# A change to a kernel

A Trainium2 kernel in Tile for eight cores. Each change is traced through the code before it is run; then its result is given, and at the end why.

## The inputs

From the reference program:

~~~python
D_MODEL = 1024
BATCH = 1
SEQ = 128
DEPTH = 4
DEC_BATCH = 1
DEC_SEQ = 512
PAST_LEN = 128
GRID_W = 64
N_MIXERS = 3
N_HEADS = 16
N_KV_HEADS = 4
HEAD_DIM = D_MODEL // N_HEADS
Q_PER_KV = N_HEADS // N_KV_HEADS
QKV_DIM = (N_HEADS + 2 * N_KV_HEADS) * HEAD_DIM
WINDOW = 128
BLOCK = 128
ROPE_THETA = 10000.0
POOL_WINDOWS = (2, 4, 8, 16)
N_POOL_GROUPS = 4
POOL_GROUP_DIM = D_MODEL // N_POOL_GROUPS
N_FFT_GROUPS = 4
FFT_GROUP_DIM = D_MODEL // N_FFT_GROUPS
D_FF = ((8 * D_MODEL // 3 + 127) // 128) * 128
CONV_W = 3
EPS = 1e-6
NEG_INF = -1e30
N_ATTN_LAYERS = (DEPTH + 2) // 3
N_POOL_LAYERS = (DEPTH + 1) // 3
N_FFT_LAYERS = DEPTH // 3
kernel_name = 'hybrid_diffusion_prefix_trunk_step'
_drawn_inputs = setup_float32
def setup_float32(seed: int = 0) -> dict:
    key = jax.random.key(0)
    ks = jax.random.split(key, 24)
    def nrm(k, shape, scale=1.0):
        return jax.random.normal(k, shape, jnp.float32) * scale
    cache_shape = (DEC_BATCH, N_ATTN_LAYERS, PAST_LEN, N_KV_HEADS, HEAD_DIM)
    return {
        'x_prompt': nrm(ks[0], (BATCH, SEQ, D_MODEL)),
        'x_sample': nrm(ks[1], (DEC_BATCH, DEC_SEQ, D_MODEL)),
        'cache_k': nrm(ks[2], cache_shape),
        'cache_v': nrm(ks[3], cache_shape),
        'c': nrm(ks[4], (DEC_BATCH, D_MODEL)),
        'c_ctx': nrm(ks[5], (D_MODEL,)),
        'norm_mix': 1.0 + nrm(ks[6], (DEPTH, D_MODEL), 0.1),
        'norm_ffn': 1.0 + nrm(ks[7], (DEPTH, D_MODEL), 0.1),
        'ada_w': nrm(ks[8], (DEPTH, D_MODEL, 6 * D_MODEL), 0.5 * D_MODEL ** -0.5),
        'ada_b': nrm(ks[9], (DEPTH, 6 * D_MODEL), 0.02),
        'attn_w_qkv': nrm(ks[10], (N_ATTN_LAYERS, D_MODEL, QKV_DIM), D_MODEL ** -0.5),
        'attn_q_norm': 1.0 + nrm(ks[11], (N_ATTN_LAYERS, HEAD_DIM), 0.1),
        'attn_k_norm': 1.0 + nrm(ks[12], (N_ATTN_LAYERS, HEAD_DIM), 0.1),
        'attn_sink': nrm(ks[13], (N_ATTN_LAYERS, N_HEADS)),
        'attn_w_o': nrm(ks[14], (N_ATTN_LAYERS, N_HEADS * HEAD_DIM, D_MODEL), (N_HEADS * HEAD_DIM) ** -0.5),
        'pool_w': nrm(ks[15], (N_POOL_LAYERS, N_POOL_GROUPS, POOL_GROUP_DIM, POOL_GROUP_DIM), POOL_GROUP_DIM ** -0.5),
        'pool_scale': 1.0 + nrm(ks[16], (N_POOL_LAYERS, D_MODEL), 0.1),
        'fnet_w': nrm(ks[17], (N_FFT_LAYERS, D_MODEL, D_MODEL), D_MODEL ** -0.5),
        'ffn_w_in': nrm(ks[18], (DEPTH, D_MODEL, 2 * D_FF), D_MODEL ** -0.5),
        'ffn_conv_w': nrm(ks[19], (DEPTH, CONV_W, 2 * D_FF), CONV_W ** -0.5),
        'ffn_conv_b': nrm(ks[20], (DEPTH, 2 * D_FF), 0.02),
        'ffn_w_out': nrm(ks[21], (DEPTH, D_FF, D_MODEL), D_FF ** -0.5),
    }
def setup_float32(seed=0):
    import zlib
    import numpy as np
    out = dict(_drawn_inputs(seed))
    spreads = {}
    factors = {'cache_k': 3.174, 'attn_q_norm': 8.0, 'attn_sink': 8.0, 'ffn_conv_b': 5.079}
    for name, (base, spread) in spreads.items():
        noise = np.random.default_rng([zlib.crc32(name.encode()), seed]).standard_normal(out[name].shape)
        drawn = base * np.exp(spread * noise) if base else spread * noise
        out[name] = __import__('jax').numpy.asarray(drawn.astype(out[name].dtype))
    for name, factor in factors.items():
        out[name] = (out[name] * factor).astype(out[name].dtype)
    return out
def setup_inputs():
    return {k: jnp.asarray(v).astype(jnp.bfloat16) for k, v in setup_float32(0).items()}
~~~

## The kernel

This version passes the check below. Parts that the changes do not touch are left out, as marked.

~~~python
import math
import numpy as np
import ml_dtypes
from concourse import mybir, bass
M8 = ("core_a", "core_b", "hbm")
ALU = mybir.AluOpType
ACT = mybir.ActivationFunctionType
AX = mybir.AxisListType
BF = mybir.dt.bfloat16
F32 = mybir.dt.float32
I32 = mybir.dt.int32
EPS = 1e-6
P = 128
CH = [(256, 0), (256, 0), (128, 1)]
KIND = [0, 1, 2, 0]
def input_shard_spec():
    return {
        "x_prompt": (None, None, M8),
        "x_sample": (None, None, M8),
        "norm_mix": (None, M8),
        "norm_ffn": (None, M8),
        "ada_w": (None, None, M8),
# ... lines 23 to 29 left out
def _bf(a):
    return np.ascontiguousarray(np.asarray(a, np.float32).astype(ml_dtypes.bfloat16))
def _tables():
# ... lines 33 to 45 left out
    rope = np.tile(np.stack([cos, sin], 0).reshape(2, 4, 128, 1, 64), (1, 1, 1, 3, 1))
    t["rope"] = _bf(rope.transpose(2, 0, 1, 3, 4).reshape(128, 2, 768))
    def pool(L, win):
        lo = win // 2
        hi = win - lo - 1
        m = np.zeros((L, L), np.float64)
        for o in range(L):
            s, e = max(o - lo, 0), min(o + hi + 1, L)
            m[s:e, o] = 1.0 / (e - s)
            m[o, o] -= 1.0
        return m
# ... lines 57 to 67 left out
    def dft(L, s):
        a = 2 * np.pi * ((np.arange(L)[:, None] * np.arange(L)[None, :]) % L) / L
        return np.cos(a) * s, np.sin(a) * s
# ... lines 71 to 80 left out
def kernel(tc, ins, outs):
    nc = tc.nc
    V, S, G, T, SP = nc.vector, nc.scalar, nc.gpsimd, nc.tensor, nc.sync
# ... lines 84 to 90 left out
    with st:
# ... lines 92 to 97 left out
        def ps(shape, dt, tag, bufs):
            return pp.tile(shape, dt, name="ps_" + tag, tag=tag, bufs=bufs)
        def after(inst, mark):
            if mark is not None:
                tc.add_manual_dep(inst.ins, mark.ins.name, mybir.DependencyInfo(mybir.DependencyClass.Sync, mybir.DependencyReason.DATA), reason="pace loads")
        def load(out, in_, mark=None):
            after(SP.dma_start(out=out, in_=in_), mark)
        ident = cp.tile([P, P], BF, name="ident")
        rows = cp.tile([64, P], BF, name="rows")
        scr = cp.tile([P, 8], F32, name="scr")
# ... lines 108 to 116 left out
        def load_ada(l, mark=None):
            t = wp.tile([P, 8, 768], BF, name="adaw", tag="adaw", bufs=1)
            src = ins["ada_w"][l].rearrange("(k p) c -> p k c", p=P)
            w = 4 if l else 2
            for h in range(0, 8, w):
                load(t[:, h:h + w], src[:, h:h + w], mark)
            adaw[l] = t
        load_ada(0)
        xin = cp.tile([P, 5, P], BF, name="xin")
# ... lines 126 to 129 left out
        def load_qkv(j, mark=None):
            t = wq1 if j == 1 else cp.tile([P, 8, 256], BF, name=f"wqkv{j}")
            src = ins["attn_w_qkv"][j].rearrange("(k p) c -> p k c", p=P)
            load(t[:, :, 0:128], src[:, :, bass.ds(pid * 128, 128)], mark)
            load(t[:, :, 128:192], src[:, :, bass.ds((pid // 2) * 64 + 1024, 64)], mark)
            load(t[:, :, 192:256], src[:, :, bass.ds((pid // 2) * 64 + 1280, 64)], mark)
            wqkv[j] = t
        def load_wo(j, mark=None):
            t = cp.tile([P, 8, P], BF, name=f"wo{j}")
            load(t[:], ins["attn_w_o"][j].rearrange("(k p) c -> p k c", p=P), mark)
            wo[j] = t
        load_qkv(0)
        masks = cp.tile([P, 2, P], BF, name="masks")
        wq1 = cp.tile([P, 8, 256], BF, name="wqkv1")
        rope = wq1[:].rearrange("p k c -> p (k c)")[:, 0:1536].rearrange("p (a f) -> p a f", a=2)
        identf = cp.tile([P, P], F32, name="identf")
        sink = cp.tile([P, 2, 16], BF, name="sink")
        gqk = cp.tile([P, 2, 2, 64], BF, name="gqk")
        ckin = cp.tile([P, 2, 2, 64], BF, name="ckin")
        cv = cp.tile([P, 2, 64], BF, name="cv")
        cw = cp.tile([32, 384], BF, name="cw")
        V.memset(cw[:], 0.0)
        def load_rope(mark):
            load(rope, tabs["rope"][:, :, :], mark)
            load(gqk[:, :, 0, :], ins["attn_q_norm"].rearrange("j d -> (j d)").partition_broadcast(P).rearrange("p (j d) -> p j d", j=2), mark)
            load(gqk[:, :, 1, :], ins["attn_k_norm"].rearrange("j d -> (j d)").partition_broadcast(P).rearrange("p (j d) -> p j d", j=2), mark)
        def load_small(mark):
            load(masks[:], tabs["masks"][:, :, :], mark)
            load(sink[:], ins["attn_sink"].rearrange("j h -> (j h)").partition_broadcast(P).rearrange("p (j h) -> p j h", j=2), mark)
            for j in range(2):
                for d in range(2):
                    load(ckin[:, j, d, :].unsqueeze(1), ins["cache_k"][0, j][:, bass.ds(pid // 2, 1), :], mark)
                load(cv[:, j, :].unsqueeze(1), ins["cache_v"][0, j][:, bass.ds(pid // 2, 1), :], mark)
            load(identf[:], tabs["identf"][:, :], mark)
        def load_conv(mark):
            for h in range(2):
                load(cw[12 * h:12 * h + 12, 0:352], ins["ffn_conv_w"].rearrange("l t c -> (l t) c")[:, bass.ds(pid * 352 + 2816 * h, 352)], mark)
                load(cw[24 + 4 * h:28 + 4 * h, 0:352], ins["ffn_conv_b"][:, bass.ds(pid * 352 + 2816 * h, 352)], mark)
        win, wout = {}, {}
        winb = [cp.tile([P, 8, 2, 384], BF, name=f"win{i}") for i in range(2)]
# ... lines 170 to 172 left out
        def q_win(l):
            a = winb[l % 2]
            src = ins["ffn_w_in"][l].rearrange("(k p) c -> p k c", p=P)
            for h in range(2):
                for k in range(0, 8, 2):
                    ldq.append(lambda mark, h=h, k=k: load(a[:, k:k + 2, h, 0:352], src[:, k:k + 2, bass.ds(pid * 352 + 2816 * h, 352)], mark))
            win[l] = a
        def q_wout(l):
            b = wp.tile([P, 3, 1024], BF, name="wout", tag="wout")
            for k in range(3):
                n = P if k < 2 else 96
                ldq.append(lambda mark, k=k, n=n: load(b[0:n, k, :], ins["ffn_w_out"][l][k * P:k * P + n], mark))
            wout[l] = b
        def q_ada(l):
            t = wp.tile([P, 8, 768], BF, name="adaw", tag="adaw", bufs=1)
            src = ins["ada_w"][l].rearrange("(k p) c -> p k c", p=P)
            for h in range(0, 8, 2):
                ldq.append(lambda mark, h=h: load(t[:, h:h + 2], src[:, h:h + 2], mark))
            adaw[l] = t
        def pace(mark, n=1):
            for f in ldq[:n]:
                f(mark)
            del ldq[:n]
        pw = cp.tile([P, 2, P], BF, name="pw")
        onehot = cp.tile([P, 8], F32, name="onehot")
        pm = cp.tile([P, 2048 + 128], BF, name="pm")
        Wp = cp.tile([P, 8, P], BF, name="Wp")
        def load_pool(mark):
            load(pw[:], ins["pool_w"][0, 0].rearrange("(k p) c -> p k c", p=P), mark)
            load(onehot[:], tabs["onehot"][bass.ds(pid * 128, 128), :], mark)
            load(pm[:], tabs["pm"][bass.ds(pid * 128, 128), :], mark)
        def prep_pool():
            for k in range(8):
                G.tensor_scalar(out=Wp[:, k, :], in0=pw[:, k % 2, :], scalar1=onehot[:, k:k + 1], scalar2=None, op0=ALU.mult)
        fw = cp.tile([P, 8, P], BF, name="fw")
        dftD = cp.tile([P, 2, 2, 256], BF, name="dftD")
        dftL = cp.tile([P, 4096 + 256], BF, name="dftL")
        def load_fft(mark):
            load(fw[:], ins["fnet_w"][0].rearrange("(k p) c -> p k c", p=P), mark)
            load(dftD[:].rearrange("p a b c -> p (a b c)"), tabs["dftD"][:, :], mark)
        def q_fft():
            ldq.append(lambda mark: load(dftL[:, 0:2048], tabs["dftL"][:, 0:2048], mark))
            ldq.append(lambda mark: load(dftL[:, 2048:], tabs["dftL"][:, 2048:], mark))
        ones = cp.tile([P, 1], BF, name="ones")
        V.memset(ones[:], 1.0 / 1024)
        onesb = cp.tile([P, P], BF, name="onesb")
        V.memset(onesb[:], 1.0)
        NT = [n // P for n, _ in CH]
        WID = [n + 2 * (n // P) for n, _ in CH]
        Hb = [[cp.tile([P, 8, WID[c] // 2], F32, name=f"H{g}_{c}") for c in range(3)] for g in range(2)]
        Ob = [cp.tile([P, 8, CH[c][0]], BF, name=f"O{c}") for c in range(3)]
        Zb = [cp.tile([P, 8, CH[c][0]], BF, name=f"Z{c}") for c in range(3)]
        Mb = cp.tile([P, 4, 8, 12], F32, name="Mb")
        KV = [cp.tile([P, 8, 128], BF, name="KV")] * 2
# ... lines 227 to 230 left out
        def bcast(dst, src, **kw):
            s = cc.sems[sem_i[0]]
            sem_i[0] += 1
            inc = cc.remote_dma_broadcast_einops(dst, src, remote_sem=s, **kw)
            cc.wait_inc(s, inc, acquire=[dst])
            return cc.last_trigger
        pt = ps([P, 64], BF, "tp", 1)
        T.transpose(pt[:, 0:49], rows[0:49, :], ident[0:49, 0:49])
        cols = cp.tile([P, 64], F32, name="cols")
        V.tensor_copy(cols[:, 0:49], pt[:, 0:49])
        csil = cp.tile([P, 8, 2], BF, name="csil")
# ... lines 242 to 244 left out
        trig = {}
        def ada(l):
            ms = sp.tile([P, 6, 2], F32, name="ms", tag="ms")
            for h in range(2):
                pa = ps([P, 6, 2], F32, "mm", 3)
                for t in range(6):
                    for k in range(4):
                        T.matmul(pa[:, t, :], lhsT=adaw[l][:, 4 * h + k, t * P:(t + 1) * P], rhs=csil[:, 4 * h + k, :], start=(k == 0), stop=(k == 3))
                trig["ms", l] = V.tensor_tensor(out=ms[:], in0=pa[:], in1=(ms[:] if h else adab[:, l, :].unsqueeze(2).broadcast_to([P, 6, 2])), op=ALU.add)
            trig[l] = bcast(Mb[:, l], ms[:].rearrange("p t c -> p (t c)"), repeat="R p f -> S p R f")
            yield
        def ada_own(l):
            mv = Mb[:, l].rearrange("p r (t c) -> p (r t) c", c=2).rearrange("p (m j) c -> p m j c", m=6)
            o = cp.tile([P, 6, 2], F32, name=f"own{l}")
            V.tensor_copy(o[:].unsqueeze(2), mv[:, :, bass.ds(pidv, 1), :])
            gs = cp.tile([P, 2, 2], F32, name=f"gs{l}")
            for w in range(2):
                V.scalar_tensor_tensor(out=gs[:, w, :], in0=o[:, 3 * w + 1, :], scalar=1.0, in1=cols[:, 40 + 4 * w + l:41 + 4 * w + l].broadcast_to([P, 2]), op0=ALU.add, op1=ALU.mult)
            sh = cp.tile([P, 2, 8, 2], BF, name=f"sh{l}")
            own[l] = (o, gs, sh)
        def ada_shift(l):
            mv = Mb[:, l].rearrange("p r (t c) -> p (r t) c", c=2).rearrange("p (m j) c -> p m j c", m=6)
            V.tensor_copy(own[l][2][:], mv[:, 0::3, :, :])
        for _ in ada(0):
            pass
        xc = [cp.tile([P, n], F32, name=f"x{c}") for c, (n, _) in enumerate(CH)]
        load_rope(trig["ms", 0])
        sq0 = []
        pq0 = ps([P, 8], F32, "sc", 4)
        for c in range(3):
            for i in range(NT[c]):
                t = 2 * c + i
                pt = ps([P, P], BF, "mm", 3)
                T.transpose(pt[:], xin[:, t, :], ident[:])
                (V.tensor_copy if i == 0 else S.copy)(xc[c][:, i * P:(i + 1) * P], pt[:])
            sq = kp.tile([P, CH[c][0]], BF, name=f"sq{c}", tag=f"sq{c}")
            S.activation(out=sq[:], in_=xc[c][:], func=ACT.Square)
            sq0.append(sq)
        for c in range(3):
            for i in range(NT[c]):
                T.matmul(pq0[:, 2 * c + i:2 * c + i + 1], lhsT=sq0[c][:, i * P:(i + 1) * P], rhs=ones[:], start=True, stop=True)
        gq8 = cp.tile([P, 2, 192], BF, name="gq8")
        cg = cp.tile([P, 2, 4, 192], BF, name="cg")
        sg_ = cp.tile([P, 2, 4, 192], BF, name="sg_")
        def prep_rope(j, V=V):
            g3 = gq8[:, j, :].rearrange("p (h d) -> p h d", h=3)
            V.tensor_copy(g3[:, 0:2, :], gqk[:, j, 0, :].unsqueeze(1).broadcast_to([P, 2, 64]))
            V.tensor_scalar(out=g3[:, 2, :], in0=gqk[:, j, 1, :], scalar1=8.0, scalar2=None, op0=ALU.mult)
            g4 = gq8[:, j, :].rearrange("p (g s e) -> p g s e", s=2, e=16)
            gw = sp.tile([P, 192], BF, name="gw", tag="gw")
            w4 = gw[:].rearrange("p (g s e) -> p g s e", s=2, e=16)
            for s_ in range(2):
                V.tensor_copy(w4[:, :, s_, :], g4[:, :, 1 - s_, :])
            V.tensor_tensor(out=cg[:, j], in0=rope[:, 0].rearrange("p (t f) -> p t f", t=4), in1=gq8[:, j, :].unsqueeze(1).broadcast_to([P, 4, 192]), op=ALU.mult)
            V.tensor_tensor(out=sg_[:, j], in0=rope[:, 1].rearrange("p (t f) -> p t f", t=4), in1=gw[:].unsqueeze(1).broadcast_to([P, 4, 192]), op=ALU.mult)
        sinks = cp.tile([P, 2, 2], F32, name="sinks")
        nsink = cp.tile([P, 2, 2], F32, name="nsink")
        ckT = cp.tile([P, 2, P], BF, name="ckT")
        def prep_attn():
            G.tensor_copy(sinks[:].unsqueeze(2), sink[:].rearrange("p j (k t) -> p j k t", t=2)[:, :, bass.ds(pidg, 1), :])
            G.tensor_scalar(out=nsink[:], in0=sinks[:], scalar1=-1.0, scalar2=None, op0=ALU.mult)
            pt = ps([P, 2, P], BF, "tp", 1)
            for j in range(2):
                T.transpose(pt[:, j], ckin[:, j].rearrange("p a d -> p (a d)"), ident[:])
            S.copy(ckT[:], pt[:])
        convc = cp.tile([P, 3, 32], F32, name="convc")
        convs = cp.tile([P, 3, 8], F32, name="convs")
        def prep_conv():
            pt = ps([P, 3, 32], BF, "tp", 1)
            for t in range(3):
                T.transpose(pt[:, t, :], cw[:, t * P:(t + 1) * P], ident[0:32, 0:32])
            V.tensor_copy(convc[:], pt[:])
            V.tensor_reduce(out=convs[:], in_=convc[:, :, 0:24].rearrange("p t (g k) -> p t g k", k=3), axis=AX.X, op=ALU.add)
        ffc = {}
        def prep_ffn(l):
            sh = own[l][2]
            pw_ = ps([P, 6, 2], F32, "tp", 1)
            for mt in range(3):
                for h in range(2):
                    for k in range(8):
                        T.matmul(pw_[:, 2 * mt + h, :], lhsT=win[l][:, k, h, mt * P:(mt + 1) * P], rhs=sh[:, 1, k, :], start=(k == 0), stop=(k == 7))
            pad = kp.tile([P, 6, 2], BF, name="pad", tag="pad")
            V.tensor_scalar(out=pad[:], in0=pw_[:], scalar1=-1.0, scalar2=None, op0=ALU.mult)
            cb = kp.tile([P, 6, 2], F32, name="cb", tag="cb")
            cvv = convs[:].rearrange("p t (h l) -> p t h l", h=2)[:, :, :, l].unsqueeze(3).broadcast_to([P, 3, 2, 2])
            cbb = convc[:, :, 24:32].rearrange("p t (h l) -> p t h l", h=2)[:, :, :, l].unsqueeze(3).broadcast_to([P, 3, 2, 2])
            c4 = cb[:].rearrange("p (t h) c -> p t h c", h=2)
            V.tensor_tensor(out=c4, in0=pw_[:].rearrange("p (t h) c -> p t h c", h=2), in1=cvv, op=ALU.mult)
            V.tensor_tensor(out=c4, in0=c4, in1=cbb, op=ALU.add)
            ffc[l] = (pad, cb)
        dgs = {}
        def prep_dg(l, mt):
            if mt == 0:
                dgs[l] = kp.tile([P, 5, 3, P], BF, name="dg", tag="dg", bufs=2)
            for h in range(2 if mt else 1):
                for i in range(3):
                    q = 12 * h + 3 * l + i
                    G.tensor_scalar(out=dgs[l][:, max(2 * mt + h - 1, 0), i, :], in0=ident[:], scalar1=convc[:, mt, q:q + 1], scalar2=None, op0=ALU.mult)
        bias = {}
        def prep_bias(l, j, conds=(0, 1), split=False):
            sh = own[l][2]
            for cd in conds:
                pb = ps([P, 256], F32, "sc", 4)
                for k in range(8):
                    T.matmul(pb[:], lhsT=sh[:, 0, k, cd:cd + 1].broadcast_to([P, P]), rhs=wqkv[j][:, k, :], start=(k == 0), stop=(k == 7))
                if split:
                    yield
                b = kp.tile([P, 256], F32, name="qb", tag=f"rb{cd}", bufs=1)
                V.tensor_copy(b[:], pb[:])
                bias[j, cd] = b
                yield
        Wcs = cp.tile([P, 8, 256], BF, name="Wcs")
        def prep_fft():
            fv = fw[:].rearrange("p (g j) c -> p g j c", j=2)
            wv = Wcs[:].rearrange("p (g t) c -> p g t c", t=2)
            for ct in range(2):
                for s_ in range(2):
                    pf = ps([P, 4, P], F32, "sc", 4)
                    for jt in range(2):
                        T.matmul(pf[:], lhsT=dftD[:, jt, s_, ct * P:(ct + 1) * P], rhs=fv[:, :, jt, :], start=(jt == 0), stop=(jt == 1))
                    V.tensor_copy(wv[:, :, ct, s_ * P:(s_ + 1) * P], pf[:])
                    yield
        fsv = cp.tile([P, 2], F32, name="fsv")
        def prep_fsv(l):
            pv = ps([P, 2], F32, "tp", 1)
            for k in range(8):
                T.matmul(pv[:], lhsT=Wcs[:, k, 0:P], rhs=own[l][2][:, 0, k, :], start=(k == 0), stop=(k == 7))
            for cd, L in ((0, 512), (1, 128)):
                V.tensor_scalar(out=fsv[:, cd:cd + 1], in0=pv[:, cd:cd + 1], scalar1=math.sqrt(L / 256), scalar2=None, op0=ALU.mult)
            yield
        bg = []
        def fill(n):
            while n > 0 and bg:
                try:
                    next(bg[0])
                    n -= 1
                except StopIteration:
                    bg.pop(0)
        def drain():
            while bg:
                fill(1)
        mhalf = cp.tile([P, 8], F32, name="mhalf")
        V.memset(mhalf[:], -0.5)
        mone = cp.tile([P, 2], F32, name="mone")
        V.memset(mone[:], -1.0)
        def rsqrt(out, v, w):
            G.tensor_tensor(out=out, in0=v, in1=mhalf[:, 0:w], op=ALU.pow)
        gen = [0, 0, 0]
        cur = [None, None, None]
        pend = [None, None, None]
        def send_a(l, w, c):
            n, cd = CH[c]
            hf = kp.tile([P, WID[c] // 2], F32, name=f"hs{c}", tag=f"hs{c}")
            sq = kp.tile([P, n], BF, name=f"sq{c}", tag=f"sq{c}")
            S.activation(out=sq[:], in_=xc[c][:], func=ACT.Square)
            V.tensor_scalar(out=hf[:].bitcast(BF)[:, 0:n], in0=xc[c][:], scalar1=own[l][1][:, w, cd:cd + 1], scalar2=None, op0=ALU.mult)
            pend[c] = (hf, sq)
        def send_b(c):
            n, cd = CH[c]
            hf, sq = pend[c]
            g = gen[c]
            gen[c] ^= 1
            pq = ps([P, 2], F32, "tp", 1)
            for i in range(NT[c]):
                T.matmul(pq[:, i:i + 1], lhsT=sq[:, i * P:(i + 1) * P], rhs=ones[:], start=True, stop=True)
            V.tensor_scalar(out=hf[:, n // 2:], in0=pq[:, 0:NT[c]], scalar1=EPS / 8, scalar2=None, op0=ALU.add)
            cur[c] = Hb[g][c]
            return bcast(Hb[g][c][:], hf[:], repeat="R p f -> S p R f")
        got = [None]
        def recv(c):
            n = CH[c][0]
            Hf = cur[c]
            v = sp.tile([P, NT[c]], F32, name="ssv", tag=f"ssv{c}")
            V.tensor_reduce(out=v[:], in_=Hf[:, :, n // 2:].rearrange("p r t -> p t r"), axis=AX.X, op=ALU.add)
            r = sp.tile([P, NT[c]], F32, name="rr", tag=f"rr{c}")
            rsqrt(r[:], v[:], NT[c])
            return Hf[:].bitcast(BF), r
        def add_x(c, psum, gain):
            V.scalar_tensor_tensor(out=xc[c][:], in0=psum, scalar=gain, in1=xc[c][:], op0=ALU.mult, op1=ALU.add)
        qkT, vt, ys = {}, {}, {}
        def qkv_mm(j, c, H):
            pq = ps([P, NT[c], 256], F32, "mm", 3)
            for i in range(NT[c]):
                for k in range(8):
                    T.matmul(pq[:, i, :], lhsT=H[:, k, i * P:(i + 1) * P], rhs=wqkv[j][:, k, :], start=(k == 0), stop=(k == 7))
            return pq
        class Post:
            def __init__(self, j, c, pqs, r):
                self.j, self.c, self.pqs, self.r = j, c, pqs, r
                self.nt = NT[c]
            def rotate(self):
                j, c, nt = self.j, self.c, self.nt
                cd = CH[c][1]
                self.qf = qf = kp.tile([P, nt, 256], BF, name="qf", tag=f"qf{nt}", bufs=2)
                for i in range(nt):
                    V.scalar_tensor_tensor(out=qf[:, i, :], in0=self.pqs[:, i, :], scalar=self.r[:, i:i + 1], in1=bias[j, cd][:], op0=ALU.mult, op1=ALU.add)
                self.sq = kp.tile([P, nt, 192], F32, name="qsq", tag=("zs0" if c == 0 else "zs1" if c == 1 else "zs2"), bufs=1)
                S.activation(out=self.sq[:], in_=qf[:, :, 0:192], func=ACT.Square)
            def rotate2(self):
                j, c, nt, qf = self.j, self.c, self.nt, self.qf
                cd = CH[c][1]
                self.t1 = t1 = kp.tile([P, nt, 192], BF, name="rt1", tag="rt1", bufs=2)
                self.qk = kp.tile([P, nt, 256], BF, name="qk", tag=f"qk{nt}", bufs=2)
                if cd == 1:
                    V.tensor_tensor(out=self.qk[:, 0, 0:128], in0=qf[:, 0, 0:128], in1=gq8[:, j, 0:128], op=ALU.mult)
                    V.tensor_tensor(out=t1[:, 0, 128:192], in0=qf[:, 0, 128:192], in1=gq8[:, j, 128:192], op=ALU.mult)
                else:
                    V.tensor_tensor(out=t1[:], in0=qf[:, :, 0:192], in1=cg[:, j, 2 * c:2 * c + nt, :], op=ALU.mult)
            def rotate3(self):
                j, c, nt, qf, t1 = self.j, self.c, self.nt, self.qf, self.t1
                if CH[c][1] == 0:
                    t2 = kp.tile([P, nt, 192], BF, name="rt2", tag="rt2", bufs=2)
                    for i in range(nt):
                        for s_ in range(2):
                            q4 = qf[:, i, 0:192].rearrange("p (g s e) -> p g s e", s=2, e=16)
                            o4 = t2[:, i].rearrange("p (g s e) -> p g s e", s=2, e=16)
                            sn = sg_[:, j, 2 * c + i, :].rearrange("p (g s e) -> p g s e", s=2, e=16)
                            V.tensor_tensor(out=o4[:, :, s_, :], in0=q4[:, :, 1 - s_, :], in1=sn[:, :, s_, :], op=ALU.mult)
                    V.tensor_tensor(out=t1[:, :, 128:192], in0=t1[:, :, 128:192], in1=t2[:, :, 128:192], op=ALU.add)
                    V.tensor_tensor(out=self.qk[:, :, 0:128], in0=t1[:, :, 0:128], in1=t2[:, :, 0:128], op=ALU.add)
            def norms(self):
                nt = self.nt
                v = sp.tile([P, nt * 3], F32, name="qv", tag=f"qv{nt}")
                V.tensor_reduce(out=v[:].rearrange("p (t h) -> p t h", t=nt), in_=self.sq[:].rearrange("p t (h d) -> p t h d", h=3), axis=AX.X, op=ALU.add)
                self.ri = kp.tile([P, nt, 3], F32, name="qr", tag=f"qr{self.c}")
                v3 = v[:].rearrange("p (t h) -> p t h", h=3)
                m3 = mhalf[:, 0:2 * nt].rearrange("p (t h) -> p t h", t=nt)
                G.tensor_scalar(out=v[:], in0=v[:], scalar1=64 * EPS, scalar2=None, op0=ALU.add)
                G.tensor_tensor(out=self.ri[:, :, 2:3], in0=v3[:, :, 2:3], in1=m3[:, :, 0:1], op=ALU.pow)
                G.tensor_tensor(out=self.ri[:, :, 0:2], in0=v3[:, :, 0:2], in1=m3, op=ALU.pow)
            def scale(self):
                c, nt, ri, qf, qk = self.c, self.nt, self.ri, self.qf, self.qk
                for i in range(nt):
                    V.tensor_scalar(out=qk[:, i, 128:256].rearrange("p (a d) -> p a d", a=2), in0=self.t1[:, i, 128:192].unsqueeze(1).broadcast_to([P, 2, 64]), scalar1=ri[:, i, 2:3], scalar2=None, op0=ALU.mult)
                yn = self.yn = kp.tile([P, nt, 2], F32, name="yn", tag=f"yn{c}")
                if c == 2:
                    self.kvs = kp.tile([P, 128], BF, name="kvs", tag="kvs")
                    G.tensor_copy(self.kvs[:, 0:64], qk[:, 0, 128:192])
                    G.tensor_copy(self.kvs[:, 64:128], qf[:, 0, 192:256])
                for i in range(nt):
                    vt[2 * c + i] = qf[:, i, 192:256]
                    ys[2 * c + i] = (ri[:, i, 0:2], yn[:, i, :])
            def negate(self):
                V.tensor_scalar(out=self.yn[:], in0=self.ri[:, :, 0:2], scalar1=-1.0, scalar2=None, op0=ALU.mult)
        def qkv_tr(c, qk):
            for i in range(NT[c]):
                pt = ps([P, 256], BF, "mm", 3)
                T.transpose(pt[:, 0:128], qk[:, i, 0:128], ident[:])
                T.transpose(pt[:, 128:256], qk[:, i, 128:256], ident[:])
                t = kp.tile([P, 256], BF, name="qkT", tag=f"qkT{2 * c + i}", bufs=1)
                (S.copy if c == 1 else V.tensor_copy)(t[:], pt[:])
                qkT[2 * c + i] = t
        def at_keys(j, t):
            if t == 4:
                return [(qkT[t][:, 128:256], vt[t], None)]
            keys = []
            for d in (-1, 0, 1):
                if 0 <= t + d < 4:
                    keys.append((qkT[t + d][:, 128:256], vt[t + d], None if d == 0 else (d + 1) // 2))
            keys.append((ckT[:, j, :], cv[:, j, :], None))
            return keys
        att = {}
        os_t = {}
        def at_mm(j, t):
# ... lines 509 to 511 left out
            for h in range(2):
                hs = slice(64 * h, 64 * h + 64)
                sc = ps([P, nk * P], F32, "sc", 4)
                for a, (kt, _, mk) in enumerate(keys):
                    T.matmul(sc[:, a * P:(a + 1) * P], lhsT=qkT[t][hs, 0:128], rhs=kt[hs, :], start=True, stop=(mk is None))
                    if mk is not None:
                        T.matmul(sc[:, a * P:(a + 1) * P], lhsT=ident[:], rhs=masks[:, mk, :], start=False, stop=True)
                scs.append(sc)
            att[t] = dict(keys=keys, scs=scs)
        def at_max(j, t):
            d = att[t]
            nk = len(d["keys"])
            mx = sp.tile([P, 2], F32, name="mx", tag="mx")
            nm = sp.tile([P, 2], F32, name="nm", tag="nm", bufs=3)
            d["es"] = es = sp.tile([P, 2], F32, name="es", tag="es", bufs=3)
            d["den"] = den = sp.tile([P, 2], F32, name="den", tag="den", bufs=3)
# ... lines 528 to 530 left out
            for h in range(2):
                V.scalar_tensor_tensor(out=nm[:, h:h + 1], in0=mx[:, h:h + 1], scalar=ys[t][1][:, h:h + 1], in1=nsink[:, j, h:h + 1], op0=ALU.mult, op1=ALU.min)
                pr = kp.tile([P, 512], BF, name="pr", tag="pr", bufs=4)
# ... lines 534 to 536 left out
        def at_exp(t):
            d = att[t]
            es, den = d["es"], d["den"]
            S.activation(out=es[:], in_=es[:], func=ACT.Exp)
            G.tensor_tensor(out=den[:], in0=den[:], in1=es[:], op=ALU.add)
            G.tensor_tensor(out=den[:], in0=den[:], in1=mone[:], op=ALU.pow)
        def at_pt(t):
            d = att[t]
            nk = len(d["keys"])
            d["pT"] = []
            for h in range(2):
                pt = ps([P, 512], BF, "mm", 3)
                for a in range(nk):
                    T.transpose(pt[:, a * P:(a + 1) * P], d["prs"][h][:, a * P:(a + 1) * P], ident[:])
                pT = kp.tile([P, 512], BF, name="pT", tag="pT", bufs=3)
                (V.tensor_copy if h == 0 else S.copy)(pT[:, 0:nk * P], pt[:, 0:nk * P])
                d["pT"].append(pT)
        def at_pv(t):
            d = att[t]
            nk = len(d["keys"])
            den = d["den"]
            po = ps([P, P], F32, "mm", 3)
            for h in range(2):
                for a, (_, vv, _m) in enumerate(d["keys"]):
                    T.matmul(po[:, 64 * h:64 * h + 64], lhsT=d["pT"][h][:, a * P:(a + 1) * P], rhs=vv, start=(a == 0), stop=(a == nk - 1))
            on = kp.tile([P, P], BF, name="on", tag="on")
            V.tensor_tensor(out=on[:].rearrange("p (h d) -> p h d", h=2), in0=po[:].rearrange("p (h d) -> p h d", h=2), in1=den[:].unsqueeze(2).broadcast_to([P, 2, 64]), op=ALU.mult)
            d["on"] = on
        def at_out(t):
            c, i = (t // 2, t % 2)
            if i == 0:
                os_t[c] = kp.tile([P, CH[c][0]], BF, name="os", tag=f"os{c}", bufs=1)
            pt = ps([P, P], BF, "tp", 1)
            T.transpose(pt[:], att[t]["on"][:], ident[:])
            V.tensor_copy(os_t[c][:, i * P:(i + 1) * P], pt[:])
            if i == NT[c] - 1:
                bcast(Ob[c][:], os_t[c][:], repeat="R p f -> S p R f")
        def wo_mm(j, c):
            pm_ = ps([P, CH[c][0]], F32, "mm", 3)
            for k in range(8):
                T.matmul(pm_[:], lhsT=wo[j][:, k, :], rhs=Ob[c][:, k, :], start=(k == 0), stop=(k == 7))
            return pm_
        def wo_half(j, c):
            pm_ = ps([P, CH[c][0]], F32, "mm", 3)
            for k in range(8):
                T.matmul(pm_[:], lhsT=wo[j][:, k, :], rhs=Ob[c][:, k, :], start=(k == 0), stop=(k == 7))
                if k == 3:
                    yield pm_
            yield pm_
        def attn_s(l, j, F, pre=None):
            g = own[l][0][:, 2, 0:1]
            H0, r0 = got[0] or recv(0)
            if pre:
                pre()
            a = Post(j, 0, qkv_mm(j, 0, H0), r0)
            H1, r1 = recv(1)
            a.rotate()
            a.rotate2()
            a.norms()
            a.rotate3()
            fill(F[0])
            if j == 0:
                S.activation(out=scr[:, 1:2], in_=mhalf[:, 0:1], func=ACT.Exp)
                prep_attn()
            b = Post(j, 1, qkv_mm(j, 1, H1), r1)
            a.scale()
            fill(F[1])
            if j == 1:
                S.activation(out=scr[:, 1:2], in_=mhalf[:, 0:1], func=ACT.Exp)
            qkv_tr(0, a.qk)
            fill(F[13])
            b.rotate()
            b.rotate2()
            b.norms()
            at_mm(j, 0)
            a.negate()
            fill(F[14])
            b.rotate3()
            b.scale()
            qkv_tr(1, b.qk)
            fill(F[15])
            at_max(j, 0)
            at_exp(0)
            fill(F[2])
            at_mm(j, 1)
            fill(F[3])
            fill(F[4])
            b.negate()
            at_max(j, 1)
            at_exp(1)
            fill(F[16])
            at_pt(0)
            at_mm(j, 2)
            at_max(j, 2)
            at_exp(2)
            fill(F[5])
            at_pt(1)
            at_pv(0)
            fill(F[6])
            at_mm(j, 3)
            at_max(j, 3)
            at_exp(3)
            if j == 0:
                prep_conv()
                prep_pool()
            fill(F[17])
            at_pv(1)
            at_out(0)
            at_pt(2)
            at_out(1)
            fill(F[7])
            at_pv(2)
            at_pt(3)
            fill(F[8])
            at_out(2)
            at_pv(3)
            wa = wo_half(j, 0)
            pa = next(wa)
            at_out(3)
            next(wa)
            add_x(0, pa[:], g)
            send_a(l, 1, 0)
            if j == 0:
                for _ in ada(1):
                    pass
            fill(F[9])
            fill(F[10])
            send_b(0)
            fill(F[11])
            pb = wo_mm(j, 1)
            add_x(1, pb[:], g)
            send_a(l, 1, 1)
            fill(F[12])
            if j == 0:
                prep_ffn(0)
            else:
                send_b(1)
        def attn_p(j):
            H, r = recv(2)
            if j == 0:
                yield from prep_bias(0, 0, (1,), True)
            p = Post(j, 2, qkv_mm(j, 2, H), r)
            yield
            p.rotate()
            p.rotate2()
            p.norms()
            p.rotate3()
            yield
            p.scale()
            p.negate()
            yield
            qkv_tr(2, p.qk)
            yield
            at_mm(j, 4)
            at_max(j, 4)
            at_exp(4)
            yield
            yield
            at_pt(4)
            yield
            at_pv(4)
            yield
            if j == 1:
                yield
            at_out(4)
            yield
            bcast(KV[j][:], p.kvs[:], repeat="R p f -> S p R f")
            yield
        def out_p(l, j):
            pm_ = wo_mm(j, 2)
            add_x(2, pm_[:], own[l][0][:, 2, 1:2])
            send_a(l, 1, 2)
            for i_out, off in ((2, 0), (3, 64)):
                SP.dma_start(out=outs[i_out][0, j], in_=KV[j][:].rearrange("p (g b) f -> p g b f", b=2)[:, :, 0, off:off + 64])
            yield
            yield
            send_b(2)
            yield
        def tok_mm(H, i, W, w, r, t, eng):
            py = ps([P, w], F32, *MS[t % 2])
            for k in range(8):
                T.matmul(py[:], lhsT=H[:, k, i * P:(i + 1) * P], rhs=W[:, k, :], start=(k == 0), stop=(k == 7))
            y = kp.tile([P, 256], BF, name="y", tag=("pT" if t == 4 else "pr"), bufs=(3 if t == 4 else 4))
            if eng == 0:
                S.activation(out=y[:, 0:w], in_=py[:], func=ACT.Copy, scale=r[:, i:i + 1])
            else:
                V.tensor_scalar(out=y[:, 0:w], in0=py[:], scalar1=r[:, i:i + 1], scalar2=None, op0=ALU.mult)
            return y
        MS = (("mm", 3), ("sc", 4))
        gp = cp.tile([P, 2], F32, name="gp")
        def pool_mm(c, ys):
            po = ps([P, CH[c][0]], F32, "mm", 3)
            if c == 2:
                T.matmul(po[:], lhsT=ys[4][:, 0:P], rhs=pm[:, 2048:2176], start=True, stop=True)
            else:
                tin = (0, 1, 2) if c == 0 else (1, 2, 3)
                for a, t in enumerate(tin):
                    T.matmul(po[:], lhsT=ys[t][:, 0:P], rhs=pm[:, 512 * t + 256 * c:512 * t + 256 * c + 256], start=(a == 0), stop=(a == 2))
            return po
        def fft_mm(c, ys):
            po = ps([P, CH[c][0]], F32, "mm", 3)
            if c == 2:
                for s_ in range(2):
                    T.matmul(po[:], lhsT=ys[4][:, s_ * P:(s_ + 1) * P], rhs=dftL[:, 4096 + 128 * s_:4224 + 128 * s_], start=(s_ == 0), stop=(s_ == 1))
            else:
                for t in range(4):
                    for s_ in range(2):
                        off = (t * 2 + s_) * 512 + 256 * c
                        T.matmul(po[:], lhsT=ys[t][:, s_ * P:(s_ + 1) * P], rhs=dftL[:, off:off + 256], start=(t == 0 and s_ == 0), stop=(t == 3 and s_ == 1))
            return po
        def fft_shift(l, c):
            cd = CH[c][1]
            if c != 1:
                V.scalar_tensor_tensor(out=xc[c][:, 0:1], in0=fsv[:, cd:cd + 1], scalar=own[l][0][:, 2, cd:cd + 1], in1=xc[c][:, 0:1], op0=ALU.mult, op1=ALU.add)
        MIX = {1: (pool_mm, Wp, 128), 2: (fft_mm, Wcs, 256)}
        def mix_s(l):
            mm, W, w = MIX[l]
            if l == 1:
                V.tensor_scalar(out=gp[:], in0=own[l][0][:, 2, :], scalar1=cols[:, 48:49], scalar2=None, op0=ALU.mult)
            else:
                fft_shift(l, 0)
            gain = gp[:, 0:1] if l == 1 else own[l][0][:, 2, 0:1]
            ys = {}
            H, r = got[0]
            for t in range(2):
                ys[t] = tok_mm(H, t, W, w, r, t, t % 2)
            H, r = recv(1)
            for t in range(2):
                ys[2 + t] = tok_mm(H, t, W, w, r, 2 + t, t % 2)
            fill(1)
            po = mm(0, ys)
            add_x(0, po[:], gain)
            send_a(l, 1, 0)
            po = mm(1, ys)
            if l == 1:
                fill(1)
            add_x(1, po[:], gain)
            send_b(0)
            send_a(l, 1, 1)
            fill(l)
            send_b(1)
            fill(4)
        def mix_p(l):
            mm, W, w = MIX[l]
            if l == 2:
                fft_shift(l, 2)
            gain = gp[:, 1:2] if l == 1 else own[l][0][:, 2, 1:2]
            H, r = recv(2)
            yield
            ys = {4: tok_mm(H, 0, W, w, r, 4, 0)}
            yield
            po = mm(2, ys)
            add_x(2, po[:], gain)
            send_a(l, 1, 2)
            yield
            yield
            sent[0] = send_b(2)
            yield
        sent = [None]
        us = [cp.tile([P, 6, 514], BF, name="us0"), cp.tile([P, 6, 130], BF, name="us1")]
        acts = [cp.tile([P, 3, CH[c][0]], BF, name=f"act{c}") for c in range(3)]
        def edges(l, cd):
            V.tensor_copy(us[cd][:, :, 0::us[cd].shape[2] - 1], ffc[l][0][:, :, cd:cd + 1].broadcast_to([P, 6, 2]))
        class Up:
            def __init__(self, l, c):
                self.l, self.c = l, c
                self.n, self.cd = CH[c]
                self.base = 1 + (256 if c == 1 else 0)
                self.rb = kp.tile([P, self.n], F32, name="rb", tag=f"rb{c}", bufs=1)
                self.late = []
            def norm(self):
                self.r = recv(self.c)[1]
            def diag(self):
                c, r = self.c, self.r
                rh = sp.tile([P, NT[c]], BF, name="rh", tag=f"rh{c}")
                V.tensor_copy(rh[:], r[:])
                rl = sp.tile([P, NT[c]], F32, name="rl", tag=f"rl{c}")
                V.tensor_tensor(out=rl[:], in0=r[:], in1=rh[:], op=ALU.subtract)
                self.D = kp.tile([P, 2, NT[c], P], BF, name="rD", tag=f"zs{c}", bufs=1)
                for e, sc in enumerate((r, rl)):
                    for i in range(NT[c]):
                        V.tensor_scalar(out=self.D[:, e, i, :], in0=ident[:], scalar1=sc[:, i:i + 1], scalar2=None, op0=ALU.mult)
            def evac(self, m, pu):
                V.tensor_tensor(out=us[self.cd][:, m, self.base:self.base + self.n], in0=pu[:], in1=self.rb[:], op=ALU.mult)
            def step(self, m):
                H = cur[self.c][:].bitcast(BF)
                pu = ps([P, self.n], F32, *MS[m % 2])
                for k in range(8):
                    i = T.matmul(pu[:], lhsT=win[self.l][:, k, m % 2, (m // 2) * P:(m // 2 + 1) * P], rhs=H[:, k, 0:self.n], start=(k == 0), stop=(k == 7))
# ... lines 826 to 828 left out
                elif m == lazy:
                    pr = ps([P, self.n], F32, "mm", 3)
                    for e in range(2):
                        T.matmul(pr[:], lhsT=onesb[:], rhs=self.D[:, e].rearrange("p t q -> p (t q)"), start=(e == 0), stop=(e == 1))
# ... lines 833 to 839 left out
        def tap(c, m, i):
            n, cd = CH[c]
            o = (256 if c == 1 else 0) + i
            return us[cd][:, m, o:o + n]
        def convv(l, c):
            n, cd = CH[c]
            q = 12 + 3 * l
            va = kp.tile([P, 256], F32, name="va", tag="va", bufs=1)
            S.activation(out=va[:, 0:n], in_=tap(c, 1, 1), func=ACT.Identity, scale=convc[:, 0, q + 1:q + 2], bias=ffc[l][1][:, 1, cd:cd + 1])
            V.scalar_tensor_tensor(out=va[:, 0:n], in0=tap(c, 1, 0), scalar=convc[:, 0, q:q + 1], in1=va[:, 0:n], op0=ALU.mult, op1=ALU.add)
            V.scalar_tensor_tensor(out=acts[c][:, 0, :], in0=tap(c, 1, 2), scalar=convc[:, 0, q + 2:q + 3], in1=va[:, 0:n], op0=ALU.mult, op1=ALU.add)
        def conv(l, c, mt):
            last, gate = conv_a(l, c, mt)
            gate()
            return last
        def conv_a(l, c, mt):
            n, cd = CH[c]
            cb = ffc[l][1]
            pc = ps([P, 2, n], F32, "sc", 4)
            for h in range(2 if mt else 1):
                for i in range(3):
                    last = T.matmul(pc[:, h, :], lhsT=dgs[l][:, max(2 * mt + h - 1, 0), i, :], rhs=tap(c, 2 * mt + h, i), start=(i == 0), stop=(i == 2))
            sg = kp.tile([P, 256], BF, name="sg", tag="sg", bufs=2)
            S.activation(out=sg[:, 0:n], in_=pc[:, 0, :], func=ACT.Silu, bias=cb[:, 2 * mt, cd:cd + 1])
            def gate():
                if mt:
                    V.scalar_tensor_tensor(out=acts[c][:, mt, :], in0=pc[:, 1, :], scalar=cb[:, 2 * mt + 1, cd:cd + 1], in1=sg[:, 0:n], op0=ALU.add, op1=ALU.mult)
                else:
                    V.tensor_tensor(out=acts[c][:, 0, :], in0=acts[c][:, 0, :], in1=sg[:, 0:n], op=ALU.mult)
            return last, gate
        zs_t, ztrig = {}, {}
        def down(l, c, mo):
            n, cd = CH[c]
            if mo == 0:
                zs_t[c] = kp.tile([P, 8, n], BF, name="zs", tag=f"zs{c}", bufs=1)
            pd = ps([P, n], F32, *MS[mo % 2])
            for kk in range(3):
                kpn = P if kk < 2 else 96
                last = T.matmul(pd[:], lhsT=wout[l][0:kpn, kk, mo * P:(mo + 1) * P], rhs=acts[c][0:kpn, kk, :], start=(kk == 0), stop=(kk == 2))
            (S.copy if mo % 2 or (l, c) == (2, 2) else V.tensor_copy)(zs_t[c][:, mo, :], pd[:])
            if mo == 7:
                ztrig[c] = bcast(Zb[c][:], zs_t[c][:], rearrange="R p S f -> S p R f")
            return last
        def zsum(l, c):
            n, cd = CH[c]
            pz = ps([P, n], F32, "sc", 4)
            for k in range(8):
                T.matmul(pz[:], lhsT=ident[:], rhs=Zb[c][:, k, :], start=(k == 0), stop=(k == 7))
            add_x(c, pz[:], own[l][0][:, 5, cd:cd + 1])
        def ffn_s(l, up_bg, tail_bg):
            def slot(i, n=1):
                pace(i, n)
                fill(1)
# ... lines 893 to 937 left out
                if mo == 5:
                    slot(i)
            pace(i, 99)
            if l < 3:
                drain()
                bg.extend(tail_bg)
            for mo in range(8):
                down(l, 1, mo)
                if mo == 5 or l == 3 and mo < 7:
                    fill(1)
            zsum(l, 0)
            if l == 3:
                fill(2)
                store(0)
                flush(1)
                fill(99)
                flush(1, ztrig[2])
                zsum(l, 1)
                store(1)
                zsum(l, 2)
                store(2)
                flush(3)
                return
            send_a(l + 1, 0, 0)
            fill(2)
            send_b(0)
            fill(1)
            zsum(l, 1)
            send_a(l + 1, 0, 1)
            fill(2)
            send_b(1)
            got[0] = recv(0)
            fill(1)
        def ffn_p(l):
            edges(l, 1)
            u = Up(l, 2)
            u.norm()
            u.diag()
            yield
            for m in range(6):
                u.step(m)
                if m == 5:
                    convv(l, 2)
                yield
            for mt in range(3):
                gate = conv_a(l, 2, mt)[1]
                yield
                gate()
            yield
            for mo in range(0, 8, 2):
                down(l, 2, mo)
                down(l, 2, mo + 1)
                yield
        def z_p(l):
            zsum(l, 2)
            send_a(l + 1, 0, 2)
            yield
            send_b(2)
            yield
        def store(c):
            cd = CH[c][1]
            for i in range(NT[c]):
                t = 2 * c + i
                pt = ps([P, P], F32, "mm", 3)
                T.transpose(pt[:], xc[c][:, i * P:(i + 1) * P], identf[:])
                ft = kp.tile([P, P], BF, name="ft", tag="ft")
                (V.tensor_copy if i == 0 else S.copy)(ft[:], pt[:])
                F = Ob[c][:].rearrange("p a b -> p (a b)")[:, i * 1024:(i + 1) * 1024]
                bcast(F.rearrange("p (r f) -> p r f", r=8), ft[:], repeat="R p f -> S p R f")
                dst = outs[1][0, t * P:(t + 1) * P, :] if cd == 0 else outs[0][0]
                outq.append((dst, F))
        outq = []
        def flush(n, mark=None):
            for d, f in outq[:n]:
                after(SP.dma_start(out=d, in_=f), mark)
            del outq[:n]
        def nop(n):
            for i in range(n):
                yield
        ada_own(0)
        for c, (n, cd) in enumerate(CH):
            hf = kp.tile([P, WID[c] // 2], F32, name=f"hs{c}", tag=f"hs{c}")
            V.tensor_scalar(out=hf[:].bitcast(BF)[:, 0:n], in0=xc[c][:], scalar1=own[0][1][:, 0, cd:cd + 1], scalar2=None, op0=ALU.mult)
            V.tensor_scalar(out=hf[:, n // 2:], in0=pq0[:, 2 * c:2 * c + NT[c]], scalar1=EPS / 8, scalar2=None, op0=ALU.add)
            gen[c] ^= 1
            cur[c] = Hb[0][c]
            mk = bcast(Hb[0][c][:], hf[:], repeat="R p f -> S p R f")
            if c == 0:
                first = mk
        ada_shift(0)
        for _ in prep_bias(0, 0, (0,)):
            pass
        load_small(first)
        load_wo(0, mk)
        load_conv(mk)
        q_win(0)
        q_wout(0)
        q_ada(1)
        pace(mk, 15)
        load_pool(mk)
        load_fft(mk)
        bg.append(attn_p(0))
        attn_s(0, 0, (0, 0, 1, 1, 0, 0, 0, 1, 0, 1, 0, 1, 0, 0, 1, 0, 0, 0), lambda: prep_rope(0))
        def prep0():
            prep_rope(1, G)
            yield
        def mods(l):
            ada_own(l)
            ada_shift(l)
            yield
        def pre_ffn(l):
            prep_ffn(l)
            prep_dg(l, 0)
            yield
        def loads(*fs):
            for f, *a in fs:
                f(*a)
            yield
        def q_attn(j):
            wqkv[j] = t = wq1
            src = ins["attn_w_qkv"][j].rearrange("(k p) c -> p k c", p=P)
            for k in (0, 4):
                ldq.append(lambda mark, k=k: load(t[:, k:k + 4, 0:128], src[:, k:k + 4, bass.ds(pid * 128, 128)], mark))
            ldq.append(lambda mark: load(t[:, :, 128:192], src[:, :, bass.ds((pid // 2) * 64 + 1024, 64)], mark))
            ldq.append(lambda mark: load(t[:, :, 192:256], src[:, :, bass.ds((pid // 2) * 64 + 1280, 64)], mark))
        def q_wo(j):
            wo[j] = t = cp.tile([P, 8, P], BF, name=f"wo{j}")
            src = ins["attn_w_o"][j].rearrange("(k p) c -> p k c", p=P)
            for k in (0, 4):
                ldq.append(lambda mark, k=k: load(t[:, k:k + 4], src[:, k:k + 4], mark))
        q_win(1)
        q_ada(2)
        q_wout(1)
        q_fft()
        ffn_s(0, [nop(1), out_p(0, 0), prep0(), mods(1), nop(1), pre_ffn(1)], [ffn_p(0)])
        mix_s(1)
        q_win(2)
        q_attn(1)
        ffn_s(1, [nop(2), z_p(0), ada(2), loads((q_ada, 3), (q_wout, 2)), prep_fft(), mods(2), mix_p(1), prep_fsv(2), pre_ffn(2)], [ffn_p(1)])
        mix_s(2)
        q_win(3)
        q_wo(1)
        ffn_s(2, [nop(2), z_p(1), ada(3), loads((q_wout, 3)), nop(2), mix_p(2), mods(3), nop(1), prep_bias(3, 1), pre_ffn(3)], [ffn_p(2)])
        bg.extend([z_p(2), attn_p(1)])
        attn_s(3, 1, (0, 3, 0, 0, 1, 0, 0, 1, 0, 1, 1, 0, 1, 1, 4, 0, 1, 1))
        def last():
            yield from ffn_p(3)
        ffn_s(3, [nop(1), out_p(3, 1), nop(2), last()], [])
~~~

## The check

Each version is built for the chip and then run in the instruction-level simulator with its race detector on. The run must end, and the outputs must be finite and agree with the reference within bounds. A version can fail by a data race, a semaphore race, a deadlock, NaN or inf, wrong values, a read of memory that it has not written, or a refusal by the build. The simulator fills memory that was never written with NaN and refuses most reads of bytes that still belong to an earlier tile. Tile gives a tile its slot at its first write; tiles of one tag take their slots in the order in which the code first writes them, while other ready work may be reordered; a deadlock over slots is found when the kernel is built.

## Change 1, to the kernel above

~~~diff
--- before.py
+++ after.py
@@ -344,7 +344,7 @@
         def prep_bias(l, j, conds=(0, 1), split=False):
             sh = own[l][2]
             for cd in conds:
-                pb = ps([P, 256], F32, "sc", 4)
+                pb = ps([P, 256], F32, *(("mm", 3) if split else ("sc", 4)))
                 for k in range(8):
                     T.matmul(pb[:], lhsT=sh[:, 0, k, cd:cd + 1].broadcast_to([P, P]), rhs=wqkv[j][:, k, :], start=(k == 0), stop=(k == 7))
                 if split:
@@ -674,9 +674,13 @@
         def attn_p(j):
             H, r = recv(2)
             if j == 0:
-                yield from prep_bias(0, 0, (1,), True)
+                g = prep_bias(0, 0, (1,), True)
+                next(g)
+                yield
             p = Post(j, 2, qkv_mm(j, 2, H), r)
             yield
+            if j == 0:
+                next(g)
             p.rotate()
             p.rotate2()
             p.norms()
@@ -1037,7 +1041,7 @@
         load_pool(mk)
         load_fft(mk)
         bg.append(attn_p(0))
-        attn_s(0, 0, (0, 0, 1, 1, 0, 0, 0, 1, 0, 1, 0, 1, 0, 0, 1, 0, 0, 0), lambda: prep_rope(0))
+        attn_s(0, 0, (0, 0, 0, 0, 0, 0, 0, 1, 0, 1, 0, 1, 0, 0, 2, 0, 0, 0), lambda: prep_rope(0))
         def prep0():
             prep_rope(1, G)
             yield
@@ -1079,7 +1083,7 @@
         q_wo(1)
         ffn_s(2, [nop(2), z_p(1), ada(3), loads((q_wout, 3)), nop(2), mix_p(2), mods(3), nop(1), prep_bias(3, 1), pre_ffn(3)], [ffn_p(2)])
         bg.extend([z_p(2), attn_p(1)])
-        attn_s(3, 1, (0, 3, 0, 0, 1, 0, 0, 1, 0, 1, 1, 0, 1, 1, 4, 0, 1, 1))
+        attn_s(3, 1, (0, 3, 0, 0, 0, 1, 0, 1, 0, 1, 1, 0, 1, 1, 4, 0, 1, 1))
         def last():
             yield from ffn_p(3)
         ffn_s(3, [nop(1), out_p(3, 1), nop(2), last()], [])
~~~

### Trace

1. The diff, hunk by hunk.
 - Hunk 1: `pb` (`[P, 256]` F32, PSUM) takes tag `"mm"` (3 slots) when `split`, else `"sc"` (4) as before.
 - Hunk 2: `attn_p(0)` steps `prep_bias` by hand as `g`. The first `next(g)` emits the matmuls. Then come a yield, `qkv_mm`, another yield, the second `next(g)` and `rotate`.
 - Hunk 3: in `attn_s(0, 0, ...)` F[2] and F[3] go 1→0 and F[14] goes 1→2.
 - Hunk 4: in `attn_s(3, 1, ...)` F[4] goes 1→0 and F[5] goes 0→1.

2. Space and bank. 256 × 4 = 1024 B of a 2 KiB bank. Pool tags stay `mm` 3 + `sc` 4 + `tp` 1 = 8 banks. The Trainium skill's PSUM page says one matmul output fits one bank and that `first_mm` clears a whole bank's bits. `pb` holds one group, `start=(k == 0)` to `stop=(k == 7)`, alone in its slot, so no other open group loses bits.

3. Is `bias[0, 1]` set before it is read? The first `next(g)` runs the loop for `cd = 1`, 8 matmuls, and stops at `if split: yield`. The second resumes at `b = kp.tile(...)`, `V.tensor_copy(b[:], pb[:])`, `bias[j, cd] = b`, and stops at the last yield, so no StopIteration escapes. `p.rotate()` follows and reads `bias[j, cd]` with cd = 1. `qkv_mm` does not use the bias. `a` and `b` read `bias[0, 0]`, built by `prep_bias(0, 0, (0,))`. Closed by the `next(g)` directly before `p.rotate()`.

4. Fill count for layer 0. Before, `attn_p(0)` took F14 matmuls, F2 copy, F3 `Post`, F7 rotate, F9 scale, F11 `qkv_tr`: six fills. Now F14 covers matmuls and `Post`, F7 copy and rotate, F9 scale, F11 `qkv_tr`: five fills on a generator with one yield fewer. The state after `attn_s` is equal, so the `KV` broadcast, `out_p(0, 0)` and the semaphore indices from `sem_i` keep their order.

5. Can the `mm` slots lock up? First writes in code order are: `pq` of a, `pq` of b, two `pt` of `qkv_tr(0)`, then `pb`, `pq` of p, two `pt` of `qkv_tr(1)`, two of `at_pt(0)`, two of `at_pt(1)`, `po` of 0, `po` of 1, two of `at_pt(2)`. Only after `at_out(1)` does F7 emit the readers of `pb` and p's `pq`. Two of three slots may thus be held across about ten later tiles.
 - With the third slot alone, does any piece need two at once? `qkv_tr` copies each `pt` to `qkT` before the next. `at_pt` copies `pt` to `pT` per head, and `at_pv` reads `pT` from SBUF. One slot suffices for each.
 - If a tile must instead wait for `pb`'s slot, its release is `V.tensor_copy(b[:], pb[:])`, needing only the eight matmuls and tag `rb1`, which has no earlier user. The release of `pq` is the `scalar_tensor_tensor` of `rotate`, needing `r`, `b` and a `qf1` slot. None depends on a blocked `mm` tile, and ready work may be reordered. No cycle.

6. Is `H` for c = 2 ready at the earlier `qkv_mm`? `cur[2] = Hb[0][2]` is broadcast in the preamble before `attn_s`, with `cc.wait_inc(s, inc, acquire=[dst])`. The next c = 2 broadcast goes to `Hb[1][2]`. The peers' preamble sends depend on nothing inside `attn_s`, so the wait ends.

7. Does `r` survive? Tag `rr2` is next written by `recv(2)` in `ffn_p`, after `rotate`. The copy's operands are legal: VectorE reads `pb` from PSUM and writes F32 to SBUF.

8. Hunk 4 by count. `ffn_p(2)` has 1+6+3+1+4 = 15 yields; after `bg.extend(tail_bg)`, `ffn_s(2)` fills 1+2+1+2+1 = 7. Eight remain: F1=3, F13=1, F14=4. Then `z_p(2)` formerly ran at F4 and F16; now at F16 (`zsum`, `send_a`) and F5 (`send_b(2)`). `attn_p(1)` starts at F17 in both, after `send_b(2)` sets `cur[2]`.

9. Does the move reorder broadcasts or strand slots? Between F16 and F5 stand `at_pt(0)`, `at_mm(2)`, `at_max`, `at_exp`: no `bcast` in the printed lines, and part of `at_max` and `at_mm` is left out. `zsum`'s `sc` tile now follows `at_max(j, 1)`, so the score tiles ahead have their readers emitted. `tp` in `send_b` is read at once by `V.tensor_scalar`, before `at_out(0)`. `Zb[2]` is next written in `ffn_s(3)`.

10. Forecast. No fault was found. The riskiest change is holding `pb` and p's `pq` in two of the three `mm` slots; it closes on `V.tensor_copy(b[:], pb[:])` and the `rotate` read, which wait for no later `mm` tile. The version is expected to pass.

Verdict before the run: it passes the check (chance of passing: 90 in 100).

### Result

The version deadlocked.

~~~text
concourse.bass_interp.DeadlockException: Deadlock detected!
Tile ps_mm_625 (needed by I-626, InstMatmult from kernel.py::561) is waiting for a slot of tag 'mm' of pool 'psum' (bufs=3); all of that tag's slots are held by ps_mm_484, ps_mm_493, ps_mm_618.
Tile pT_623 (needed by I-624, InstTensorCopy from kernel.py::552) is waiting for a slot of tag 'pT' (without tag= or offset=, a tile's tag is its name) of pool 'work' (bufs=3); all of that tag's slots are held by pT_573, pT_579, pT_616.
If the tiles on a line above must be live at the same time, raise bufs= for their tag or give some of them another tag.
Core 0, ins I-627, InstMatmult from kernel.py::561 deadlocked waiting for instruction I-626, InstMatmult from kernel.py::561 to start in instruction I-627
Core 0, ins I-628, InstMatmult from kernel.py::561 deadlocked waiting for instruction I-627, InstMatmult from kernel.py::561 to start in instruction I-628
Core 0, ins I-633, InstTensorTensor from kernel.py::563 deadlocked waiting for instruction I-628, InstMatmult from kernel.py::561 to complete in instruction I-633
Core 0, ins I-633, InstTensorTensor from kernel.py::563 deadlocked waiting for instruction I-631, InstMatmult from kernel.py::561 to complete in instruction I-633
Core 0, ins I-635, InstMatmult from kernel.py::516 deadlocked waiting for instruction I-631, InstMatmult from concourse/ke
~~~

## Trying a fix

The message names a ring. `ps_mm_625` is `po` of `at_pv(0)`, first written by I-626. All three `mm` slots are held: 484 is `pb`, 493 (eight matmuls later) is p's `pq`, 618 is the second `pt` of `at_pt(1)`. Tile 618 is freed by I-624, which needs `pT_623`; 573 and 579 come from `at_pt(0)`, 616 from `at_pt(1)`, and `at_pv(0)` must read the first two before a `pT` slot frees. The readers of 484 and 493 stand only at F[7], after `at_pt(2)`, and did not come forward. Step 5 took one spare slot as enough and overlooked `pT`. The late second `next(g)` set this off. A repair must leave two `mm` slots: copying `pb` directly after `Post` does so, keeping the tag and counts. Other `prep_bias` calls use `sc`. The message is cut at its end.

~~~diff
--- before.py
+++ after.py
@@ -679,7 +679,7 @@
                 yield
             p = Post(j, 2, qkv_mm(j, 2, H), r)
-            yield
             if j == 0:
                 next(g)
+            yield
             p.rotate()
             p.rotate2()
~~~

`pb` is now copied to SBUF within F[14], before `qkv_tr(1)`, so only p's `pq` stays in `mm` until F[7], as in the passing kernel. `po` of `at_pv(0)` then has a slot beside tile 618. Yields, broadcasts and first writes in PSUM keep their order. `pq` is held earlier than in the passing kernel, across `qkv_tr(1)`, whose tiles need one slot each. A second fault hidden in the fourth hunk remains the main risk; it looks small. Chance of passing: 88 in 100.

The patched version passed the check.

The run confirms that with `pb` copied in F[14] the check passes; no run tested the fourth hunk alone, and the patched version was not run on a chip. It cures the fault for the check. It gives up only the late copy beside `rotate`; the `mm` tag and the fill counts stay. The cause says `at_pv(0)` "must read the first two before a `pT` slot frees"; head 0's three matmuls, reading `pT_573`, suffice. Nor must a repair leave two `mm` slots: a fourth `pT` slot would let tile 618 be copied out and so also break the reported ring, but no run tried it and its room in SBUF was not counted.

## Why change 1 failed

The rule that decides is a count over two tags: where `pt` waits for a `pT` slot, `po` must be written to free one, and the readers of the parked tiles do not come forward, `mm` needs two slots beside every parked tile. It comes from the code, and the message confirms the holders. Before the change `pb` sat in `"sc"` and was copied at F[2]=1, so only the prefix `pq` was parked in `mm`: 1 + 2 = 3.

On a chip. The build stops while the instructions are being ordered, so no program exists and nothing reaches a chip.

The trace in hindsight. Step 5 went wrong. It asked the right question, found "Two of three slots may thus be held", and then closed with "`at_pt` copies `pt` to `pT` per head, and `at_pv` reads `pT` from SBUF. One slot suffices for each." It took the copy's destination as always free. Counting `pT` as step 5 counted `mm`, two heads twice against `bufs=3`, would have shown that `pt` and `po` are wanted together.

It also leaned on "ready work may be reordered" to let the late readers of `pb` and `pq` overtake the jam. Nothing printed promises that they will be taken in time, and the message lists both tiles as still held. Step 10 repeats the same closure. The fill counts of steps 4 and 8 hold; the patched version keeps them and passes.

To carry over. When a change keeps a PSUM tile parked across later tiles of its tag, count the slots wanted at once along the code between its write and its reader, including tiles that cannot be evacuated because the destination tag, here `pT`, is full. Do not rely on a reader written later being moved forward to free the slot.
